# A change to a kernel

A Trainium2 kernel in Tile. Each change is traced through the code before it is run; then its result is given, and at the end why.

## The inputs

From the reference program:

~~~python
D_MODEL = 1024
BATCH = 1
SEQ = 2048
DEPTH = 1
CHUNK = 64
Q_BLOCK = 128
DIFF_HEADS = 4
DIFF_HEAD_DIM = 64
DIFF_V_DIM = 2 * DIFF_HEAD_DIM
DIFF_WIDTH = DIFF_HEADS * DIFF_V_DIM
RET_HEADS = 4
RET_KEY_DIM = 64
RET_V_DIM = 128
RET_WIDTH = RET_HEADS * RET_V_DIM
MIX_WIDTH = DIFF_WIDTH + RET_WIDTH
D_FF = 2816
CONV_WIDTH = 3
EPS = 1e-6
IN_SPLIT = (DIFF_HEADS * 2 * DIFF_HEAD_DIM, DIFF_HEADS * 2 * DIFF_HEAD_DIM, DIFF_WIDTH,
            RET_HEADS * RET_KEY_DIM, RET_HEADS * RET_KEY_DIM, RET_WIDTH, RET_WIDTH)
IN_WIDTH = sum(IN_SPLIT)
kernel_name = "hymba_style_diffattn_retention_convffn"
_first_inputs = setup_inputs
_narrow_inputs = setup_inputs
_drawn_inputs = setup_inputs
def setup_inputs(seed: int = 0) -> dict:
    key = jax.random.key(seed)
    ks = jax.random.split(key, 20)
    nrm = lambda k, shape, s: jax.random.normal(k, shape, jnp.float32) * s
    L = DEPTH
    return {
        "x": nrm(ks[0], (BATCH, SEQ, D_MODEL), 1.0),
        "norm_mix_g": 1.0 + nrm(ks[1], (L, D_MODEL), 0.02),
        "w_in": nrm(ks[2], (L, D_MODEL, IN_WIDTH), D_MODEL ** -0.5),
        "lambda_q1": nrm(ks[3], (L, DIFF_HEAD_DIM), 0.1),
        "lambda_k1": nrm(ks[4], (L, DIFF_HEAD_DIM), 0.1),
        "lambda_q2": nrm(ks[5], (L, DIFF_HEAD_DIM), 0.1),
        "lambda_k2": nrm(ks[6], (L, DIFF_HEAD_DIM), 0.1),
        "diff_subln_g": 1.0 + nrm(ks[7], (L, DIFF_V_DIM), 0.02),
        "ret_gn_g": 1.0 + nrm(ks[8], (L, RET_WIDTH), 0.02),
        "w_out": nrm(ks[9], (L, MIX_WIDTH, D_MODEL), MIX_WIDTH ** -0.5),
        "norm_ffn_g": 1.0 + nrm(ks[10], (L, D_MODEL), 0.02),
        "w_up": nrm(ks[11], (L, D_MODEL, 2 * D_FF), D_MODEL ** -0.5),
        "conv_w": nrm(ks[12], (L, CONV_WIDTH, D_FF), CONV_WIDTH ** -0.5),
        "conv_b": nrm(ks[13], (L, D_FF), 0.02),
        "w_down": nrm(ks[14], (L, D_FF, D_MODEL), D_FF ** -0.5),
        "final_norm_g": 1.0 + nrm(ks[15], (D_MODEL,), 0.02),
    }
def setup_inputs(seed=0):
    import zlib
    import numpy as np
    out = dict(_first_inputs(seed))
    spreads = {}
    factors = {'lambda_q1': 3.863,
     'lambda_k1': 2.802,
     'lambda_q2': 8.0,
     'diff_subln_g': 5.207,
     'ret_gn_g': 7.732,
     'norm_ffn_g': 4.268,
     'conv_b': 6.111,
     'final_norm_g': 2.862}
    for name, (base, spread) in spreads.items():
        noise = np.random.default_rng([zlib.crc32(name.encode()), seed]).standard_normal(out[name].shape)
        drawn = base * np.exp(spread * noise) if base else spread * noise
        out[name] = __import__('jax').numpy.asarray(drawn.astype(out[name].dtype))
    for name, factor in factors.items():
        out[name] = (out[name] * factor).astype(out[name].dtype)
    return out
def setup_inputs(seed=0):
    out = dict(_narrow_inputs(seed))
    wider = {'lambda_q2': 11.7, 'diff_subln_g': 3.31, 'ret_gn_g': 3.36, 'final_norm_g': 3.22}
    for name, times in wider.items():
        mean = out[name].mean()
        out[name] = (mean + times * (out[name] - mean)).astype(out[name].dtype)
    return out
def setup_inputs(seed=0):
    import zlib
    import numpy as np
    out = dict(_drawn_inputs(seed))
    spreads = {}
    factors = {'lambda_q2': 8.0}
    for name, (base, spread) in spreads.items():
        noise = np.random.default_rng([zlib.crc32(name.encode()), seed]).standard_normal(out[name].shape)
        drawn = base * np.exp(spread * noise) if base else spread * noise
        out[name] = __import__('jax').numpy.asarray(drawn.astype(out[name].dtype))
    for name, factor in factors.items():
        out[name] = (out[name] * factor).astype(out[name].dtype)
    return out
~~~

## The kernel

This version passes the check below. Parts that the changes do not touch are left out, as marked.

~~~python
import math
from contextlib import ExitStack
import concourse.bass as bass
import concourse.tile as tile
from concourse import mybir
from concourse.masks import make_identity
from concourse._compat import with_exitstack
F32 = mybir.dt.float32
F32R = mybir.dt.float32r
AF = mybir.ActivationFunctionType
ALU = mybir.AluOpType
PSUM = bass.MemoryType.PSUM
DRAM = bass.MemoryType.DRAM
P = 128
S = 2048
D = 1024
KD = D // P
W = 512
NTG = S // W
DFF = 2816
NC_FF = DFF // P
H = 4
HALF = 1024
EPS = 1e-6
SLOPE = [2.0 ** (-8.0 * (h + 1) / H) for h in range(H)]
LAM_INIT = 0.8 - 0.6 * math.exp(-0.3 * 0)
P0_SHIFT = 11.0 * math.log(2.0)
BIG = 1.0e30
SQ_CLAMP = 2.0 ** 64 - 2.0 ** 40
SQ_SCALE = 2.0 ** -20
SUM_LIMIT = (2.0 ** 128 - 2.0 ** 105) * SQ_SCALE * SQ_SCALE
def f32(ap):
    return ap.bitcast(F32)
@with_exitstack
def block_kernel(ctx: ExitStack, tc: tile.TileContext, x, norm_mix_g, w_in, lq1, lk1, lq2, lk2,
# ... lines 36 to 42 left out
    dram = ctx.enter_context(tc.tile_pool(name="dram", bufs=1, space=DRAM))
    const = ctx.enter_context(tc.tile_pool(name="const", bufs=1))
    small = ctx.enter_context(tc.tile_pool(name="small", bufs=4))
    qk_s = [[dram.tile([2, P, S], F32, name=f"qk_s{t}_{h}") for h in range(H)] for t in range(2)]
    v_s = [dram.tile([2, S, P], F32, name=f"v_s{h}") for h in range(H)]
    rqk_s = [[dram.tile([P, S], F32, name=f"rqk_s{t}_{p}") for p in range(2)] for t in range(2)]
    rv_s = dram.tile([S, W], F32, name="rv_s")
    rg_s = dram.tile([S, W], F32, name="rg_s")
    o_s = [dram.tile([2, P, S], F32, name=f"o_s{h}") for h in range(2 * H)]
    x1_s = [dram.tile([P, D], F32, name=f"x1_s{j}") for j in range(S // P)]
    ident = const.tile([P, P], F32, name="ident")
    make_identity(nc, ident)
    ones = const.tile([P, P], F32, name="ones")
    nc.vector.memset(ones, 1.0)
    sqone = const.tile([P, 1], F32, name="sqone")
    nc.vector.memset(sqone, SQ_SCALE * SQ_SCALE)
    mhalf = const.tile([P, 8], F32, name="mhalf")
    nc.vector.memset(mhalf, -0.5)
    mone = const.tile([P, 1], F32, name="mone")
    nc.vector.memset(mone, -1.0)
    NV = 2 * KD + 4 * NC_FF + 1
    vecs = const.tile([P, NV], F32, name="vecs")
    def turn_vectors(pool, n):
        v_ps = pool.tile([P, W], F32, name="px")
        nc.tensor.transpose(out=v_ps[:, :P], in_=rows, identity=ident)
        nc.vector.tensor_copy(out=vecs[:, n], in_=v_ps[:, n])
    gmix, gffn = vecs[:, 0:KD], vecs[:, KD:2 * KD]
    cb = vecs[:, 2 * KD:2 * KD + NC_FF]
    cw = vecs[:, 2 * KD + NC_FF:2 * KD + 4 * NC_FF].rearrange("p (j c) -> p j c", j=3)
    def rstd_of(ss, n, scale):
        r = small.tile([P, 8], F32, name="rstd", bufs=4)[:, :n]
        nc.gpsimd.tensor_scalar(out=r, in0=ss, scalar1=scale, scalar2=EPS, op0=ALU.mult, op1=ALU.add)
        nc.gpsimd.tensor_tensor(out=r, in0=r, in1=mhalf[:, :n], op=ALU.pow)
        return r
    def norm_tile(xt, pool):
        ss = small.tile([P, 2], F32, name="ss", bufs=8)
        for j in range(2):
            junk = pool.tile([P, W], F32, name="junk", bufs=1)
            nc.scalar.activation(out=junk, in_=xt[:, j * W:(j + 1) * W], func=AF.Square, accum_out=ss[:, j:j + 1])
        nc.gpsimd.tensor_tensor(out=ss[:, 0:1], in0=ss[:, 0:1], in1=ss[:, 1:2], op=ALU.add)
        return rstd_of(ss[:, 0:1], 1, 1.0 / D)
    def transpose_steps(xts, g, hi, lo, psum):
        def step(k):
            ps = psum.tile([P, W], F32, name="px")
            for t in range(4):
                nc.tensor.transpose(out=ps[:, t * P:(t + 1) * P], in_=xts[t][:, k * P:(k + 1) * P], identity=ident)
            nc.scalar.activation(out=hi[:, k, :], in_=ps, func=AF.Identity, scale=g[:, k:k + 1])
            nc.vector.scalar_tensor_tensor(out=lo[:, k, :], in0=ps, scalar=g[:, k:k + 1], in1=f32(hi[:, k, :]),
                                           op0=ALU.mult, op1=ALU.subtract)
        return [(0.44, lambda k=k: step(k)) for k in range(KD)]
    def split(hi, lo, raw, eng=None):
        nc.scalar.copy(out=hi, in_=raw)
        (eng or nc.gpsimd).tensor_tensor(out=lo, in0=raw, in1=f32(hi), op=ALU.subtract)
    def mm3(ps, sh, sl, mh, ml, start, stop):
        nc.tensor.matmul(out=ps, lhsT=sh, rhs=mh, start=start, stop=False)
        nc.tensor.matmul(out=ps, lhsT=sh, rhs=ml, start=False, stop=False)
        nc.tensor.matmul(out=ps, lhsT=sl, rhs=mh, start=False, stop=stop)
    clock = [0.0]
    waiting = []
    class Later:
        def __init__(self, us, fn):
            self.at, self.fn = clock[0] + us, fn
            waiting.append(self)
        def now(self):
            if self.fn is not None:
                fn, self.fn = self.fn, None
                waiting.remove(self)
                fn()
    def issue(step):
        cost, fn = step
        fn()
        clock[0] += cost
        for w in list(waiting):
            if w.at <= clock[0]:
                w.now()
    def settle():
        while waiting:
            waiting[0].now()
    def run(steps):
        for step in steps:
            issue(step)
    def merge(*streams, soon=None, hold=None):
        total = [sum(c for c, _ in st) + 1e-9 for st in streams]
        if soon:
            total = [f * t for f, t in zip(soon, total)]
        done, at_, led = [0.0] * len(streams), [0] * len(streams), []
        while True:
            left_ = [n for n in range(len(streams)) if at_[n] < len(streams[n])]
            if not left_:
                return
            n = min(left_, key=lambda n: (done[n] + 0.5 * streams[n][at_[n]][0]) / total[n])
            traced = nc.cur_bb.bb.instructions
            start = len(traced)
            issue(streams[n][at_[n]])
            if hold is not None:
                pe = [i for i in traced[start:] if i.engine == mybir.EngineType.PE]
                if pe and n == 0:
                    led.append((clock[0], pe[-1]))
                elif pe and n == len(streams) - 1:
                    while len(led) > 1 and led[1][0] <= clock[0] - hold:
                        led.pop(0)
                    if led and led[0][0] <= clock[0] - hold:
                        tc.add_manual_dep(pe[0], led[0][1].name, mybir.DependencyInfo(
                            mybir.DependencyClass.NoSync, mybir.DependencyReason.DATA), reason="issue order")
            done[n] += streams[n][at_[n]][0]
            at_[n] += 1
    def weave(*streams):
        out_ = []
        total = [sum(c for c, _ in st) + 1e-9 for st in streams]
        done, at_ = [0.0] * len(streams), [0] * len(streams)
        while True:
            left_ = [n for n in range(len(streams)) if at_[n] < len(streams[n])]
            if not left_:
                return out_
            n = min(left_, key=lambda n: (done[n] + 0.5 * streams[n][at_[n]][0]) / total[n])
            out_.append(streams[n][at_[n]])
            done[n] += streams[n][at_[n]][0]
            at_[n] += 1
# ... lines 161 to 163 left out
    ps_m = stage_ctx.enter_context(tc.tile_pool(name="ps_m", bufs=2, space=PSUM, side="right"))
    ps_x = left.enter_context(tc.tile_pool(name="ps_x", bufs=2, space=PSUM))
    stage = stage_ctx.enter_context(tc.tile_pool(name="stage", bufs=4, side="right"))
    hA = right.enter_context(tc.tile_pool(name="hA", bufs=1, side="right"))
    wpool = right.enter_context(tc.tile_pool(name="w_in", bufs=9, side="right"))
    CW = 256
    def load_raw(g, q):
        raw = wpool.tile([P, 2, CW], F32, name="raw", bufs=3)
        nc.sync.dma_start(out=raw, in_=w_in[2 * q * P:2 * (q + 1) * P, g * CW:(g + 1) * CW]
                          .rearrange("(k p) c -> p k c", p=P))
        return raw
    def split_w(raws, g, k, eng):
        a = wpool.tile([P, CW], F32R, name="wh")
        b = wpool.tile([P, CW], F32R, name="wl")
        split(a, b, raws[k // 2][:, k % 2, :], eng)
        if k % 2 == 1 and len(raws) < KD // 2:
            raws.append(load_raw(g, len(raws)))
        return a, b
    def norm_load(tg, xp=None):
        xts = []
        for t in range(4):
            xt = (xp or stage).tile([P, D], F32, name="xt" if xp else "st")
            nc.sync.dma_start(out=xt, in_=x[(tg * 4 + t) * P:(tg * 4 + t + 1) * P, :])
            r = norm_tile(xt, stage)
            nc.vector.tensor_scalar(out=xt, in0=xt, scalar1=r, scalar2=None, op0=ALU.mult)
            xts.append(xt)
        return xts
    def norm_steps(tg, pool, hT, psum=None, xp=None):
        steps = []
        def begin():
            xts = norm_load(tg, xp)
            hi = pool.tile([P, KD, W], F32R, name="hh")
            lo = pool.tile([P, KD, W], F32R, name="hl")
            hT[tg] = (hi, lo)
            steps.extend(transpose_steps(xts, gmix, hi, lo, psum or ps_x))
        begin()
        return steps
    def norm_later(tg):
        d = []
        return [(0.01, lambda: d.extend(norm_steps(tg, hA, hT)))] + \
            [(0.44, lambda k=k: d[k][1]()) for k in range(KD)]
    def store_T(g, tg, c, ps):
        ts = slice(tg * W, (tg + 1) * W)
        st = stage.tile([P, D], F32R, name="st")
        if g >= 6:
            nc.scalar.activation(out=f32(st[:, :W]), in_=ps, func=AF.Identity, scale=1.0 if g == 6 else 0.125)
            nc.sync.dma_start(out=rqk_s[g - 6][c][:, ts], in_=f32(st[:, :W]))
        else:
            h = (g % 2) * 2 + c
            sc = -0.125 / SLOPE[h] if g < 2 else 1.0
            nc.scalar.activation(out=st[:, :W], in_=ps, func=AF.Identity, scale=sc)
            def low():
                nc.vector.scalar_tensor_tensor(out=st[:, W:], in0=ps, scalar=sc, in1=f32(st[:, :W]),
                                               op0=ALU.mult, op1=ALU.subtract)
                nc.sync.dma_start(out=qk_s[g // 2][h][:, :, ts].rearrange("l p t -> p l t"),
                                  in_=f32(st).rearrange("p (l t) -> p l t", l=2))
            Later(1.5, low)
    def store_N(g, tt, ps):
        rows = slice(tt * P, (tt + 1) * P)
        st = stage.tile([P, D], F32R, name="st")
        if g < 6:
            nc.scalar.activation(out=st[:, :CW], in_=ps, func=AF.Identity)
            def low():
                nc.vector.tensor_tensor(out=st[:, CW:2 * CW], in0=ps, in1=f32(st[:, :CW]), op=ALU.subtract)
                for j in range(2):
                    nc.sync.dma_start(out=v_s[2 * (g - 4) + j][:, rows, :].rearrange("l t e -> t l e"),
                                      in_=f32(st[:, :2 * CW]).rearrange("p (l h e) -> p l h e", l=2, h=2)[:, :, j, :])
            Later(1.0, low)
        else:
            if g < 10:
                nc.scalar.activation(out=f32(st[:, :CW]), in_=ps, func=AF.Identity)
            else:
                nc.scalar.activation(out=f32(st[:, :CW]), in_=ps, func=AF.Tanh, scale=0.5)
                nc.vector.scalar_tensor_tensor(out=f32(st[:, :CW]), in0=f32(st[:, :CW]), scalar=1.0, in1=ps,
                                               op0=ALU.add, op1=ALU.mult)
            nc.sync.dma_start(out=(rv_s if g < 10 else rg_s)[rows, (g % 2) * CW:(g % 2 + 1) * CW],
                              in_=f32(st[:, :CW]))
    def project_steps(hT, tgs, order, eng, w=None):
        steps = []
        cur = {"w": w, "next": [], "raw": None}
        def unit_steps(n, g, tg, sub, is_first, is_last):
            isT = g in (0, 1, 2, 3, 6, 7)
            def step(k):
                if n == 0 and is_first and k == 0 and cur["w"] is None:
                    raws = [load_raw(g, 0), load_raw(g, 1)]
                    cur["w"] = [split_w(raws, g, kk, eng) for kk in range(KD)]
                if is_first and k == 0 and n + 1 < len(order):
                    cur["raw"] = [load_raw(order[n + 1], 0), load_raw(order[n + 1], 1)]
                hh, hl = hT[tg]
                if k == 0:
                    cur["ps"] = ps_m.tile([P, W], F32, name="pm")
                wh, wl = cur["w"][k]
                if isT:
                    cs = slice(sub * P, (sub + 1) * P)
                    mm3(cur["ps"], wh[:, cs], wl[:, cs], hh[:, k, :], hl[:, k, :], k == 0, k == KD - 1)
                else:
                    hs = slice(sub * P, (sub + 1) * P)
                    mm3(cur["ps"][:, :CW], hh[:, k, hs], hl[:, k, hs], wh, wl, k == 0, k == KD - 1)
                if is_last and n + 1 < len(order):
                    cur["next"].append(split_w(cur["raw"], order[n + 1], k, eng))
                if k == KD - 1:
                    if isT:
                        store_T(g, tg, sub, cur["ps"])
                    else:
                        store_N(g, tg * 4 + sub, cur["ps"][:, :CW])
                    if is_last:
                        cur["w"], cur["next"] = cur["next"], []
            return [(0.65 if isT else 0.33, lambda k=k: step(k)) for k in range(KD)]
        for n, g in enumerate(order):
            units = [(tg, sub) for tg in tgs for sub in range(2 if g in (0, 1, 2, 3, 6, 7) else 4)]
            for u, (tg, sub) in enumerate(units):
                steps += unit_steps(n, g, tg, sub, u == 0, u == len(units) - 1)
        return steps
    tab = left.enter_context(tc.tile_pool(name="tab", bufs=1))
    rt = left.enter_context(tc.tile_pool(name="rt", bufs=1))
    kv = left.enter_context(tc.tile_pool(name="kv", bufs=2))
    hB_ctx = ExitStack()
    hB = hB_ctx.enter_context(tc.tile_pool(name="hB", bufs=1))
    ps_b = hB_ctx.enter_context(tc.tile_pool(name="ps_b", bufs=4, space=PSUM))
    hT = {}
    xn = hB_ctx.enter_context(tc.tile_pool(name="xn", bufs=5))
    scratch = xn.tile([P, D], F32, name="xt")
    rows = scratch[:, :P]
    nc.vector.memset(rows, 0.0)
    nc.scalar.dma_start(out=rows[0:KD, :], in_=norm_mix_g[0].rearrange("(k p) -> k p", p=P))
    steps0 = norm_steps(0, hA, hT, ps_b)
    turn_vectors(ps_b, slice(0, KD))
    raw0 = [load_raw(6, 0), load_raw(6, 1)]
    w0 = [split_w(raw0, 6, k, nc.vector) for k in range(KD)]
    run(steps0)
    B0 = project_steps(hT, [0, 1], [6, 7, 8, 9, 10, 11, 0, 1, 2, 3, 4, 5], nc.vector, w0)
    merge(norm_steps(1, hB, hT, ps_b, xn), B0[:2 * KD])
    B0 = B0[2 * KD:]
    run(B0[:6 * KD])
    B0 = B0[6 * KD:]
    o = KD
    for src, n in ((norm_ffn_g[0], KD), (conv_b[0], NC_FF), (conv_w[0], NC_FF), (conv_w[1], NC_FF),
                   (conv_w[2], NC_FF), (diff_subln_g[0], 1)):
        nc.sync.dma_start(out=rows[o:o + n, :], in_=src.rearrange("(k p) -> k p", p=P))
        o += n
    turn_vectors(ps_b, slice(KD, NV))
    gsub = const.tile([P, 1], F32, name="gsub")
    nc.gpsimd.tensor_scalar(out=gsub, in0=vecs[:, NV - 1:NV], scalar1=1.0 - LAM_INIT, scalar2=0.0,
                            op0=ALU.mult, op1=ALU.add)
    lam4 = scratch[:, P:P + 256].rearrange("p (j c) -> p j c", j=4)
    for j, l in enumerate((lq1, lk1, lq2, lk2)):
        nc.sync.dma_start(out=lam4[:, j, :], in_=l.broadcast_to([P, 64]))
    lprod = scratch[:, 384:512].rearrange("p (j c) -> p j c", j=2)
    lsum = small.tile([P, 2], F32, name="lsum", bufs=1)
    for j in range(2):
        nc.vector.tensor_tensor(out=lprod[:, j, :], in0=lam4[:, 2 * j, :], in1=lam4[:, 2 * j + 1, :], op=ALU.mult)
        nc.vector.tensor_reduce(out=lsum[:, j:j + 1], in_=lprod[:, j, :], axis=mybir.AxisListType.X, op=ALU.add)
    lexp = small.tile([P, 2], F32, name="lexp", bufs=1)
    nc.scalar.activation(out=lexp, in_=lsum, func=AF.Exp)
    neglam = const.tile([P, 1], F32, name="neglam")
    nc.vector.tensor_tensor(out=neglam, in0=lexp[:, 0:1], in1=lexp[:, 1:2], op=ALU.subtract)
    nc.vector.tensor_scalar(out=neglam, in0=neglam, scalar1=LAM_INIT, scalar2=-1.0,
                            op0=ALU.add, op1=ALU.mult)
    OFF = S - P
    dist = tab.tile([P, S], F32, name="dist")
    pin = tc.keep_in_program_order
    nc.gpsimd.iota(dist, pattern=[[1, S]], base=-OFF, channel_multiplier=-1, allow_small_or_imprecise_dtypes=True)
    pin(nc.scalar.activation(out=dist, in_=dist, func=AF.Abs))
    nc.gpsimd.memset(dist[0:64, OFF + 64:OFF + P], BIG)
    lg = [math.log1p(-2.0 ** (-5 - h)) for h in range(4)]
    ikq = xn.tile([P, D], F32, name="xt")[:, :P]
    nc.gpsimd.iota(ikq, pattern=[[1, P]], base=0, channel_multiplier=-1, allow_small_or_imprecise_dtypes=True)
    pin(nc.scalar.activation(out=ikq, in_=ikq, func=AF.Abs))
    irow = xn.tile([P, D], F32, name="xt")[:, :P]
    nc.gpsimd.iota(irow, pattern=[[1, P]], base=1, channel_multiplier=0, allow_small_or_imprecise_dtypes=True)
    icol = tab.tile([P, 1], F32, name="icol")
    nc.gpsimd.iota(icol, pattern=[[0, 1]], base=127, channel_multiplier=-1, allow_small_or_imprecise_dtypes=True)
    dtab = tab.tile([P, 2, 2, P], F32, name="dtab")
    qdec = tab.tile([P, 2, P], F32, name="qdec")
    kdec = tab.tile([P, 2, 2], F32, name="kdec")
# ... lines 339 to 346 left out
    gn = tab.tile([P, 2, 256], F32, name="gn")
    nc.sync.dma_start(out=gn.rearrange("p a b -> p (a b)"), in_=ret_gn_g.broadcast_to([P, W]))
    qbd = [tab.tile([P, 2, 2, P], F32, name=f"qbd{j}") for j in range(2)]
    for j in range(2):
        nc.gpsimd.memset(qbd[j], 0.0)
    gam = tab.tile([P, 2], F32, name="gam")
    state = [tab.tile([P, P], F32, name=f"state{p}") for p in range(2)]
# ... lines 354 to 361 left out
    ps_q = left.enter_context(tc.tile_pool(name="ps_q", bufs=3, space=PSUM))
    ps_o = left.enter_context(tc.tile_pool(name="ps_o", bufs=1, space=PSUM))
    pools = (kv, left.enter_context(tc.tile_pool(name="sp", bufs=5)),
             left.enter_context(tc.tile_pool(name="at", bufs=2)), left.enter_context(tc.tile_pool(name="ob", bufs=1)), 1)
    def retention_steps(units):
        steps = []
        for p, g in units:
            d = {}
            def load(p=p, g=g, d=d):
                rows = slice(g * 256, (g + 1) * 256)
                cs = slice(p * 256, (p + 1) * 256)
                d["qT"] = qT = rt.tile([P, 2, P], F32, name="rqT")
                nc.sync.dma_start(out=qT, in_=rqk_s[0][p][:, rows].rearrange("d (b t) -> d b t", b=2))
                d["kT"] = kT = rt.tile([P, 2, P], F32, name="rkT")
                nc.sync.dma_start(out=kT, in_=rqk_s[1][p][:, rows].rearrange("d (b t) -> d b t", b=2))
                d["v"] = v = rt.tile([P, 2, 256], F32, name="rv")
                nc.sync.dma_start(out=v, in_=rv_s[rows, cs].rearrange("(b t) e -> t b e", b=2))
                d["sg"] = sg = rt.tile([P, 2, 256], F32, name="rg")
                nc.sync.dma_start(out=sg, in_=rg_s[rows, cs].rearrange("(b t) e -> t b e", b=2))
                nc.vector.scalar_tensor_tensor(out=sg, in0=sg, scalar=0.5, in1=gn[:, p:p + 1, :].broadcast_to([P, 2, 256]),
                                               op0=ALU.mult, op1=ALU.mult)
                for j in range(2):
                    js = slice(j * 64, (j + 1) * 64)
                    nc.scalar.copy(out=qbd[0][js, j], in_=qT[js])
                    nc.vector.tensor_tensor(out=qbd[1][js, j], in0=qT[js],
                                            in1=qdec[js, p:p + 1, :].broadcast_to([64, 2, P]), op=ALU.mult)
            def scores(p=p, d=d):
                kT = d["kT"]
                k_ps = ps_x.tile([P, 2, 2, 64], F32, name="px")
                for b in range(2):
                    nc.tensor.transpose(out=k_ps[:, b].rearrange("p j d -> p (j d)"), in_=kT[:, b, :], identity=ident)
                d["kd"] = kd = rt.tile([P, 2, 2, 64], F32, name="rkd")
# ... lines 394 to 396 left out
                d["aT"] = aT = rt.tile([P, 2, 2, P], F32, name="raT")
                s_ps = ps_x.tile([P, 2, 2, P], F32, name="px")
# ... lines 399 to 401 left out
            def block(b, p=p, d=d):
# ... lines 403 to 405 left out
                u_ps = ps_x.tile([P, P], F32, name="px")
# ... lines 407 to 409 left out
                o_ps = ps_x.tile([P, 2, P], F32, name="px")
# ... lines 411 to 416 left out
                if b == 0:
                    d["y"] = rt.tile([P, 2, 2, P], F32, name="ry")
                y = d["y"]
                mv = small.tile([P, 2, 2], F32, name="mv")
                for j in range(2):
                    st6 = small.tile([P, 6], F32, name="st6")
# ... lines 423 to 425 left out
                def norm():
                    for j in range(2):
                        nc.vector.tensor_scalar(out=y[:, b, j, :], in0=o_ps[:, j, :], scalar1=mv[:, j, 0:1],
                                                scalar2=r[:, j:j + 1], op0=ALU.subtract, op1=ALU.mult)
                d["norm"] = Later(3.0, norm)
            def gate(d=d):
                d["norm"].now()
                yf = d["y"].rearrange("p b j e -> p (b j e)")
                nc.vector.tensor_tensor(out=yf, in0=yf, in1=d["sg"].rearrange("p b e -> p (b e)"), op=ALU.mult)
            def store(p=p, g=g, d=d):
                t_ps = ps_x.tile([P, 2, 2, P], F32, name="px")
# ... lines 437 to 439 left out
                stf = stage.tile([P, D], F32R, name="st")
# ... lines 441 to 443 left out
                def low():
                    nc.vector.tensor_tensor(out=st[:, 1], in0=tv, in1=f32(st[:, 0]), op=ALU.subtract)
                    for j in range(2):
                        nc.sync.dma_start(out=o_s[4 + 2 * p + j][:, :, g * 256:(g + 1) * 256].rearrange("l e t -> e l t"),
                                          in_=f32(st[:, :, j, :]))
# ... lines 449 to 453 left out
    def attention_steps(pools, hs, tbs, ahead):
        kv, sp, at, ob, nob = pools
        nk = (tbs[-1] + 1) * W
        heads, pairs = {}, []
        def load_head(h):
            kst = []
            for i in range(2):
                kt = kv.tile([P, S], F32R, name="kst", bufs=3)[:, :nk]
# ... lines 462 to 466 left out
            for c in range(nk // W):
                for l in range(2):
                    t = kv.tile([P, 4, P], F32R, name="v", bufs=8)
# ... lines 470 to 472 left out
        def load_q(d):
            h, b0 = d["h"], d["b0"]
            d["q"] = []
            for i in range(2):
                for l in range(2):
                    qt = kv.tile([P, 256], F32R, name=f"q{i}{l}")
                    for u in range(2):
                        nc.sync.dma_start(out=f32(qt[u * 64:(u + 1) * 64, :]),
                                          in_=qk_s[0][h][l, i * 64:(i + 1) * 64, b0 * P:b0 * P + 256])
                    d["q"].append(qt)
# ... lines 483 to 487 left out
        def score_steps(n, t):
# ... lines 489 to 494 left out
            def step(i, k0):
                grp = d["grp"]
                if i == 0 and k0 == 0:
                    if t == 0 and d["j"] == 0:
                        grp["sum0"] = small.tile([P, 4], F32, name="sum0")
                        grp["ssum"] = small.tile([P, 4], F32, name="ssum")
# ... lines 501 to 504 left out
                if k0 == 0:
                    if nk > HALF:
                        loc[i] = sp.tile([P, S], F32, name="s")
                    elif i == 0:
                        both = sp.tile([P, S], F32, name="s")
# ... lines 510 to 513 left out
                ps = ps_q.tile([P, W], F32, name="pq")
# ... lines 515 to 517 left out
                m2 = small.tile([P, 1], F32, name="m", bufs=8)
# ... lines 519 to 526 left out
                if i == 0:
                    mb = small.tile([P, 1], F32, name="mb")
# ... lines 529 to 532 left out
                sum1 = small.tile([P, 1], F32, name="sum1")
                nc.scalar.activation(out=s[:, :nkt], in_=s[:, :nkt], func=AF.Exp, bias=m2, scale=-1.0, accum_out=sum1)
                rs1 = small.tile([P, 1], F32, name="rs1")
# ... lines 536 to 541 left out
                def differ(c):
                    cs = slice(c * W, min((c + 1) * W, nkt))
                    nc.vector.scalar_tensor_tensor(out=s0[:, cs], in0=s1[:, cs], scalar=rs1, in1=s0[:, cs],
                                                   op0=ALU.mult, op1=ALU.add)
# ... lines 546 to 548 left out
        def value_steps(n):
            d = pairs[n]
            nb = d["b0"] + 2
            loc = {}
            def turn(kp):
                for t in range(2):
                    for later in d["a"][t][1][:kp // 2 + 1]:
                        later.now()
                a_ps = ps_q.tile([P, 2, 2, P], F32, name="pq")
                for u in range(2):
                    for t in range(2):
                        kb = 2 * kp + u
                        nc.tensor.transpose(out=a_ps[:, u, t, :], in_=d["a"][t][0][:, kb * P:(kb + 1) * P], identity=ident)
                ah = at.tile([P, 2, 256], F32R, name="ah")
                al = at.tile([P, 2, 256], F32R, name="al")
                apf = a_ps.rearrange("p u t q -> p u (t q)")
                nc.scalar.copy(out=ah, in_=apf)
                loc[kp] = (ah, al, apf)
            def low(kp):
                ah, al, apf = loc[kp]
                nc.vector.tensor_tensor(out=al, in0=apf, in1=f32(ah), op=ALU.subtract)
            def product(kp):
                if kp == 0:
                    loc["o"] = ps_o.tile([P, 256], F32, name="o_ps")
                vt = heads[d["h"]][1]
                ah, al, _ = loc[kp]
                for u in range(2):
                    kb = 2 * kp + u
                    mm3(loc["o"], vt[0][kb], vt[1][kb], ah[:, u, :], al[:, u, :], kb == 0, kb == nb - 1)
            def close():
                grp = d["grp"]
                if n >= nob and "sums" in pairs[n - nob]:
                    pairs[n - nob]["sums"].now()
                while d["j"] == 0 and len(last_finish) >= nob:
                    last_finish.pop(0).now()
                if d["j"] == 0:
                    grp["oT"] = ob.tile([P, W], F32, name="oT")
                qs = slice(d["j"] * 256, (d["j"] + 1) * 256)
                nc.scalar.copy(out=grp["oT"][:, qs], in_=loc["o"])
                d["sq"] = sq = ob.tile([P, 256], F32, name="sq")
                nc.vector.tensor_scalar(out=sq, in0=loc["o"], scalar1=SQ_CLAMP, scalar2=-SQ_CLAMP,
                                        op0=ALU.min, op1=ALU.max)
                nc.gpsimd.tensor_tensor(out=sq, in0=sq, in1=sq, op=ALU.mult)
                d["sums"] = Later(6.0, lambda: sums(n))
            half_ = nb // 2
            st = []
            lead = LEAD
            for kp in range(min(lead, half_)):
                st += [(0.44, lambda kp=kp: turn(kp)), (0.01, lambda kp=kp: low(kp))]
            for kp in range(half_):
                if kp + lead < half_:
                    st.append((0.44, lambda kp=kp: turn(kp + lead)))
                st.append((0.65, lambda kp=kp: product(kp)))
                if kp + lead < half_:
                    st.append((0.01, lambda kp=kp: low(kp + lead)))
            st.append((0.01, close))
            return st
        def sums(n):
            d = pairs[n]
            ss_ps = ps_x.tile([P, 2], F32, name="px")
            for t in range(2):
                nc.tensor.matmul(out=ss_ps[:, t:t + 1], lhsT=d["sq"][:, t * P:(t + 1) * P], rhs=sqone,
                                 start=True, stop=True)
            nc.vector.tensor_copy(out=d["grp"]["ssum"][:, 2 * d["j"]:2 * d["j"] + 2], in_=ss_ps)
            if d["j"] == 0:
                return
            grp = d["grp"]
            rc = small.tile([P, 4], F32, name="rc")
            nc.vector.reciprocal(out=rc, in_=grp["sum0"])
            tt = small.tile([P, 4], F32, name="tt")
            nc.vector.tensor_tensor(out=tt, in0=grp["ssum"], in1=rc, op=ALU.mult)
            nc.vector.tensor_tensor(out=tt, in0=tt, in1=rc, op=ALU.mult)
            ok = small.tile([P, 4], F32, name="ok")
            nc.gpsimd.tensor_scalar(out=ok, in0=tt, scalar1=SUM_LIMIT, scalar2=None, op0=ALU.is_lt)
            nc.gpsimd.tensor_scalar(out=tt, in0=tt, scalar1=SUM_LIMIT, scalar2=0.0, op0=ALU.min, op1=ALU.max)
            f = rstd_of(tt, 4, 1.0 / (P * SQ_SCALE * SQ_SCALE))
            nc.gpsimd.tensor_tensor(out=rc, in0=rc, in1=ok, op=ALU.mult)
            nc.gpsimd.tensor_tensor(out=f, in0=f, in1=rc, op=ALU.mult)
            grp["dg"] = []
            while last_finish:
                last_finish.pop(0).now()
            for t in range(4):
                dg = ob.tile([P, P], F32, name="dg", bufs=4)
                nc.gpsimd.tensor_scalar(out=dg, in0=ident, scalar1=f[:, t:t + 1], scalar2=0.0,
                                        op0=ALU.mult, op1=ALU.add)
                grp["dg"].append(dg)
            last_finish.append(Later(13.0, lambda: finish(n)))
        def finish(n):
            d = pairs[n]
            grp, h, tb = d["grp"], d["h"], d["tb"]
            b_ps = ps_x.tile([P, W], F32, name="px")
            for t in range(4):
                nc.tensor.matmul(out=b_ps[:, t * P:(t + 1) * P], lhsT=ones, rhs=grp["dg"][t], start=True, stop=True)
            oT = grp["oT"]
            nc.vector.scalar_tensor_tensor(out=oT, in0=b_ps, scalar=gsub, in1=oT, op0=ALU.mult, op1=ALU.mult)
            stf = stage.tile([P, D], F32R, name="st")
            st = stf.rearrange("p (l t) -> p l t", l=2)
            split(st[:, 0, :], st[:, 1, :], oT, nc.vector if tbs[-1] == 3 else None)
            nc.sync.dma_start(out=o_s[h][:, :, tb * W:(tb + 1) * W].rearrange("l e t -> e l t"), in_=f32(st))
        def begin():
            load_head(hs[0])
            load_q(pairs[0])
        N = len(pairs)
        steps = [(0.01, begin)] + score_steps(0, 0) + score_steps(0, 1)
        if N > 1:
            steps += score_steps(1, 0)
        for n in range(N):
            during, after = [], []
            if n + 1 < N:
                during = score_steps(n + 1, 1)
            if n + 2 < N:
                sc = score_steps(n + 2, 0)
                during, after = during + sc[:len(sc) // 2], sc[len(sc) // 2:]
            steps += weave(value_steps(n), during) + after
        return steps
    def out_proj_steps(todo):
        steps = []
        cur = {"w": [], "next": [], "raw": []}
        def load_raw_o(n):
            k = len(cur["raw"])
            raw = wo.tile([P, W], F32, name="wraw", bufs=2)
            nc.sync.dma_start(out=raw, in_=w_out[k * P:(k + 1) * P, n * W:(n + 1) * W])
            cur["raw"].append(raw)
        def split_o(n, k):
            a = wo.tile([P, W], F32R, name="woh", bufs=8)
            b = wo.tile([P, W], F32R, name="wol", bufs=8)
            split(a, b, cur["raw"][k], nc.vector if k % 2 else nc.gpsimd)
            if len(cur["raw"]) < 2 * H:
                load_raw_o(n)
            return a, b
        def load_o(n, tt):
            rows = slice(tt * P, (tt + 1) * P)
            oh = wo.tile([P, 2, 2 * H, P], F32R, name="oh")
            for k in range(2 * H):
                nc.sync.dma_start(out=f32(oh[:, :, k, :]), in_=o_s[k][:, :, rows].rearrange("l e t -> e l t"))
            xt = wo.tile([P, W], F32, name="xt", bufs=XB)
            nc.sync.dma_start(out=xt[:, :W], in_=x[rows, n * W:(n + 1) * W])
            return oh, xt
        def step(u, k):
            n, tt = todo[u]
            change = u + 1 < len(todo) and todo[u + 1][0] != n
            if k == 0:
                if u == 0:
                    for _ in range(2):
                        load_raw_o(n)
                    cur["o"] = load_o(n, tt)
                    cur["w"] = [split_o(n, kk) for kk in range(2 * H)]
                if change:
                    cur["raw"], cur["next"] = [], []
                    for _ in range(2):
                        load_raw_o(todo[u + 1][0])
                cur["ps"] = ps_m.tile([P, W], F32, name="pm")
                if u + 1 < len(todo):
                    cur["on"] = load_o(*todo[u + 1])
            oh, xt = cur["o"]
            wh, wl = cur["w"][k]
            mm3(cur["ps"], oh[:, 0, k, :], oh[:, 1, k, :], wh, wl, k == 0, k == 2 * H - 1)
            if change:
                cur["next"].append(split_o(todo[u + 1][0], k))
            if k == 2 * H - 1:
                nc.vector.tensor_tensor(out=xt[:, :W], in0=cur["ps"], in1=xt[:, :W], op=ALU.add)
                nc.sync.dma_start(out=x1_s[tt][:, n * W:(n + 1) * W], in_=xt[:, :W])
                if u + 1 < len(todo):
                    cur["o"] = cur["on"]
                if change:
                    cur["w"] = cur["next"]
        return [(0.65, lambda u=u, k=k: step(u, k)) for u in range(len(todo)) for k in range(2 * H)]
    DIFF_FIRST = [0, 1, 2, 3, 4, 5, 6, 7, 8, 9, 10, 11]
    SOON, AH1, LEAD = (1.0, 1.0, 1.0), 1, 2
    XB = 2
    H1, H2, H3 = 10.0, None, 5.0
    SOON2, SOON3 = (1.0, 1.0, 1.0), (1.0, 1.0, 1.0)
    merge(attention_steps(pools, range(H), [0, 1], AH1), retention_steps([(p, g) for g in range(4) for p in range(2)]),
          project_steps(hT, [2], DIFF_FIRST, nc.gpsimd) + norm_later(3), soon=SOON, hold=H1)
    merge(attention_steps(pools, range(H), [2], 2), retention_steps([(p, g) for g in range(4, 6) for p in range(2)]),
          project_steps(hT, [3], DIFF_FIRST, nc.gpsimd), soon=SOON2, hold=H2)
    settle()
    right.close()
    wo_ctx = ExitStack()
    wo = wo_ctx.enter_context(tc.tile_pool(name="wo", bufs=2, side="right"))
    outp = out_proj_steps([(0, t) for t in range(12)] + [(1, t) for t in range(16)] + [(0, t) for t in range(12, 16)])
    n_side = 21 * 2 * H
    merge(attention_steps(pools, range(H), [3], 2), retention_steps([(p, g) for g in range(6, 8) for p in range(2)]),
          outp[:n_side], soon=SOON3, hold=H3)
    settle()
    left.close()
    fA = ctx.enter_context(tc.tile_pool(name="fA", bufs=1))
    fw = ctx.enter_context(tc.tile_pool(name="fw", bufs=3))
    ps_t = ctx.enter_context(tc.tile_pool(name="ps_t4", bufs=2, space=PSUM))
    gfin = fA.tile([P, D], F32, name="gfin")
    nc.sync.dma_start(out=gfin, in_=final_norm_g.rearrange("(l d) -> l d", l=1).broadcast_to([P, D]))
    halo = fA.tile([P, NC_FF, 2], F32, name="halo")
    nc.vector.memset(halo, 0.0)
    def h2T_steps(half):
        steps, res = [], []
        for tg in range(2):
            d = {}
            def begin(tg=tg, d=d):
                ys = []
                for t in range(4):
                    y = fA.tile([P, D], F32, name="y", bufs=4)
                    nc.sync.dma_start(out=y, in_=x1_s[half * 8 + 4 * tg + t])
                    r = norm_tile(y, fA)
                    nc.vector.tensor_scalar(out=y, in0=y, scalar1=r, scalar2=None, op0=ALU.mult)
                    ys.append(y)
                hi = fA.tile([P, KD, W], F32R, name="h2h", bufs=2)
                lo = fA.tile([P, KD, W], F32R, name="h2l", bufs=2)
                res.append((hi, lo))
                d["steps"] = transpose_steps(ys, gffn, hi, lo, ps_t)
            steps.append((0.01, begin))
            steps += [(0.44, lambda k=k, d=d: d["steps"][k][1]()) for k in range(KD)]
        return steps, res
    def up_w(half, c, eng=None):
        ws = []
        for part in range(2):
            raw = fw.tile([P, D], F32, name="raw")
            col = part * DFF + c * P
            nc.sync.dma_start(out=raw.rearrange("p (k c) -> p k c", k=KD),
                              in_=w_up[:, col:col + P].rearrange("(k p) c -> p k c", p=P))
            a = fw.tile([P, KD, P], F32R, name="wh")
            b = fw.tile([P, KD, P], F32R, name="wl")
            split(a.rearrange("p k c -> p (k c)"), b.rearrange("p k c -> p (k c)"), raw, eng)
            ws.append((a, b))
        return ws
# ... lines 773 to 778 left out
    fa = ctx.enter_context(tc.tile_pool(name="fa", bufs=2))
    ps_u = ctx.enter_context(tc.tile_pool(name="ps_u", bufs=2, space=PSUM))
    ps_d = ctx.enter_context(tc.tile_pool(name="ps_d", bufs=2, space=PSUM))
    G = 2
    def down_w(c):
        raw = fw.tile([P, D], F32, name="raw")
        nc.sync.dma_start(out=raw, in_=w_down[c * P:(c + 1) * P, :])
        a = fa.tile([P, D], F32R, name="dh")
        b = fa.tile([P, D], F32R, name="dl")
        split(a, b, raw)
        return a, b
    def up_steps(half, c, h2, gs, ds):
        d = {}
        def step(tg, part, k):
            if tg == 0 and part == 0 and k == 0:
                d["ws"] = ahead_w.pop((half, c), None) or up_w(half, c)
                d["g"] = (fa.tile([P, HALF], F32R, name="gh"), fa.tile([P, HALF], F32R, name="gl"))
                gs.append(d["g"])
                d["prev"] = halo[:, c, :]
            if k == 0:
                d[part] = ps_u.tile([P, W], F32, name="pa" if part == 0 else "pb")
# ... lines 800 to 805 left out
            if part == 0:
                pa = d[0]
                asb = fa.tile([P, W + 2], F32, name="asb")
# ... lines 809 to 811 left out
                cv = d["cv"] = fa.tile([P, W], F32, name="cv")
# ... lines 813 to 828 left out
    def down_steps(half, c0, gs, ds, x1):
        last = c0 + G >= NC_FF
        cur = {}
        def step(tt, n, q):
            rows = slice(tt * P, (tt + 1) * P)
            ns = slice(n * W, (n + 1) * W)
            if q == 0:
                cur["ps"] = ps_d.tile([P, W], F32, name="pd")
# ... lines 837 to 840 left out
            nc.vector.tensor_tensor(out=x1[tt][:, ns], in0=cur["ps"], in1=x1[tt][:, ns], op=ALU.add)
# ... lines 842 to 850 left out
    def load_x1(half):
        x1 = []
        for tt in range(8):
            x1.append(fa.tile([P, D], F32, name="x1", bufs=8))
            nc.sync.dma_start(out=x1[tt], in_=x1_s[half * 8 + tt])
        return x1
# ... lines 857 to 880 left out
_INS = ['x', 'norm_mix_g', 'w_in', 'lambda_q1', 'lambda_k1', 'lambda_q2', 'lambda_k2', 'diff_subln_g',
        'ret_gn_g', 'w_out', 'norm_ffn_g', 'w_up', 'conv_w', 'conv_b', 'w_down', 'final_norm_g']
def kernel(**inputs):
# ... lines 884 to 888 left out
    for name in _INS:
        a = _np.ascontiguousarray(inputs[name])
        arrays[f"in_{name}_dram"] = a
        args.append(nc.dram_tensor(f"in_{name}_dram", a.shape, mybir.dt.from_np(a.dtype), kind="ExternalInput").ap())
    args.append(nc.dram_tensor("out_0_dram", (1, S, D), F32, kind="ExternalOutput").ap())
# ... lines 894 to 898 left out
~~~

## The check

Each version is built for the chip and then run in the instruction-level simulator with its race detector on. The run must end, and the outputs must be finite and agree with the reference within bounds. A version can fail by a data race, a semaphore race, a deadlock, NaN or inf, wrong values, a read of memory that it has not written, or a refusal by the build. The simulator fills memory that was never written with NaN and refuses most reads of bytes that still belong to an earlier tile. Tile gives a tile its slot at its first write; tiles of one tag take their slots in the order in which the code first writes them, while other ready work may be reordered; a deadlock over slots is found when the kernel is built.

## Change 1, to the kernel above

~~~diff
--- before.py
+++ after.py
@@ -52,8 +52,6 @@
     x1_s = [dram.tile([P, D], F32, name=f"x1_s{j}") for j in range(S // P)]
     ident = const.tile([P, P], F32, name="ident")
     make_identity(nc, ident)
-    ones = const.tile([P, P], F32, name="ones")
-    nc.vector.memset(ones, 1.0)
     sqone = const.tile([P, 1], F32, name="sqone")
     nc.vector.memset(sqone, SQ_SCALE * SQ_SCALE)
     mhalf = const.tile([P, 8], F32, name="mhalf")
@@ -179,29 +177,31 @@
         if k % 2 == 1 and len(raws) < KD // 2:
             raws.append(load_raw(g, len(raws)))
         return a, b
-    def norm_load(tg, xp=None):
-        xts = []
+    def norm_load(tg, tiles):
         for t in range(4):
-            xt = (xp or stage).tile([P, D], F32, name="xt" if xp else "st")
-            nc.sync.dma_start(out=xt, in_=x[(tg * 4 + t) * P:(tg * 4 + t + 1) * P, :])
-            r = norm_tile(xt, stage)
-            nc.vector.tensor_scalar(out=xt, in0=xt, scalar1=r, scalar2=None, op0=ALU.mult)
-            xts.append(xt)
-        return xts
-    def norm_steps(tg, pool, hT, psum=None, xp=None):
-        steps = []
-        def begin():
-            xts = norm_load(tg, xp)
-            hi = pool.tile([P, KD, W], F32R, name="hh")
-            lo = pool.tile([P, KD, W], F32R, name="hl")
-            hT[tg] = (hi, lo)
-            steps.extend(transpose_steps(xts, gmix, hi, lo, psum or ps_x))
-        begin()
-        return steps
-    def norm_later(tg):
-        d = []
-        return [(0.01, lambda: d.extend(norm_steps(tg, hA, hT)))] + \
-            [(0.44, lambda k=k: d[k][1]()) for k in range(KD)]
+            nc.sync.dma_start(out=tiles[t], in_=x[(tg * 4 + t) * P:(tg * 4 + t + 1) * P, :])
+            r = norm_tile(tiles[t], stage)
+            nc.vector.tensor_scalar(out=tiles[t], in0=tiles[t], scalar1=r, scalar2=None, op0=ALU.mult)
+        return tiles
+    def norm_steps(tg, pool, hT, psum, xp, name="xt"):
+        xts = norm_load(tg, [xp.tile([P, D], F32, name=name) for t in range(4)])
+        hi = pool.tile([P, KD, W], F32R, name="hh")
+        lo = pool.tile([P, KD, W], F32R, name="hl")
+        hT[tg] = (hi, lo)
+        return transpose_steps(xts, gmix, hi, lo, psum)
+    def norm_later(tg, pool, hT, xp):
+        d = {}
+        def load():
+            both = [xp.tile([P, 2 * D], F32, name="s") for t in range(2)]
+            d["x"] = norm_load(tg, [both[t // 2][:, t % 2 * D:(t % 2 + 1) * D] for t in range(4)])
+        def turn(k):
+            if k == 0:
+                hi = pool.tile([P, KD, W], F32R, name="hh")
+                lo = pool.tile([P, KD, W], F32R, name="hl")
+                hT[tg] = (hi, lo)
+                d["steps"] = transpose_steps(d["x"], gmix, hi, lo, ps_x)
+            d["steps"][k][1]()
+        return [(0.01, load)], [(0.44, lambda k=k: turn(k)) for k in range(KD)]
     def store_T(g, tg, c, ps):
         ts = slice(tg * W, (tg + 1) * W)
         st = stage.tile([P, D], F32R, name="st")
@@ -286,7 +286,7 @@
     rows = scratch[:, :P]
     nc.vector.memset(rows, 0.0)
     nc.scalar.dma_start(out=rows[0:KD, :], in_=norm_mix_g[0].rearrange("(k p) -> k p", p=P))
-    steps0 = norm_steps(0, hA, hT, ps_b)
+    steps0 = norm_steps(0, hA, hT, ps_b, stage, "st")
     turn_vectors(ps_b, slice(0, KD))
     raw0 = [load_raw(6, 0), load_raw(6, 1)]
     w0 = [split_w(raw0, 6, k, nc.vector) for k in range(KD)]
@@ -623,22 +623,19 @@
             nc.gpsimd.tensor_scalar(out=tt, in0=tt, scalar1=SUM_LIMIT, scalar2=0.0, op0=ALU.min, op1=ALU.max)
             f = rstd_of(tt, 4, 1.0 / (P * SQ_SCALE * SQ_SCALE))
             nc.gpsimd.tensor_tensor(out=rc, in0=rc, in1=ok, op=ALU.mult)
-            nc.gpsimd.tensor_tensor(out=f, in0=f, in1=rc, op=ALU.mult)
-            grp["dg"] = []
+            ff = small.tile([P, 4], F32, name="ff")
+            nc.gpsimd.tensor_tensor(out=ff, in0=f, in1=rc, op=ALU.mult)
+            grp["f"] = ff
             while last_finish:
                 last_finish.pop(0).now()
-            for t in range(4):
-                dg = ob.tile([P, P], F32, name="dg", bufs=4)
-                nc.gpsimd.tensor_scalar(out=dg, in0=ident, scalar1=f[:, t:t + 1], scalar2=0.0,
-                                        op0=ALU.mult, op1=ALU.add)
-                grp["dg"].append(dg)
             last_finish.append(Later(13.0, lambda: finish(n)))
         def finish(n):
             d = pairs[n]
             grp, h, tb = d["grp"], d["h"], d["tb"]
             b_ps = ps_x.tile([P, W], F32, name="px")
             for t in range(4):
-                nc.tensor.matmul(out=b_ps[:, t * P:(t + 1) * P], lhsT=ones, rhs=grp["dg"][t], start=True, stop=True)
+                nc.tensor.transpose(out=b_ps[:, t * P:(t + 1) * P], in_=grp["f"][:, t:t + 1].broadcast_to([P, P]),
+                                    identity=ident)
             oT = grp["oT"]
             nc.vector.scalar_tensor_tensor(out=oT, in0=b_ps, scalar=gsub, in1=oT, op0=ALU.mult, op1=ALU.mult)
             stf = stage.tile([P, D], F32R, name="st")
@@ -661,11 +658,12 @@
                 during, after = during + sc[:len(sc) // 2], sc[len(sc) // 2:]
             steps += weave(value_steps(n), during) + after
         return steps
-    def out_proj_steps(todo):
+    def out_proj_steps(todo, whole):
+        ks = [0, 1, 2, 4, 5, 6, 7, 3]
         steps = []
         cur = {"w": [], "next": [], "raw": []}
         def load_raw_o(n):
-            k = len(cur["raw"])
+            k = ks[len(cur["raw"])]
             raw = wo.tile([P, W], F32, name="wraw", bufs=2)
             nc.sync.dma_start(out=raw, in_=w_out[k * P:(k + 1) * P, n * W:(n + 1) * W])
             cur["raw"].append(raw)
@@ -676,11 +674,13 @@
             if len(cur["raw"]) < 2 * H:
                 load_raw_o(n)
             return a, b
-        def load_o(n, tt):
+        def load_part(oh, tt, k):
+            nc.sync.dma_start(out=f32(oh[:, :, k, :]), in_=o_s[k][:, :, tt * P:(tt + 1) * P].rearrange("l e t -> e l t"))
+        def load_o(n, tt, parts):
             rows = slice(tt * P, (tt + 1) * P)
             oh = wo.tile([P, 2, 2 * H, P], F32R, name="oh")
-            for k in range(2 * H):
-                nc.sync.dma_start(out=f32(oh[:, :, k, :]), in_=o_s[k][:, :, rows].rearrange("l e t -> e l t"))
+            for k in parts:
+                load_part(oh, tt, k)
             xt = wo.tile([P, W], F32, name="xt", bufs=XB)
             nc.sync.dma_start(out=xt[:, :W], in_=x[rows, n * W:(n + 1) * W])
             return oh, xt
@@ -691,18 +691,20 @@
                 if u == 0:
                     for _ in range(2):
                         load_raw_o(n)
-                    cur["o"] = load_o(n, tt)
+                    cur["o"] = load_o(n, tt, ks)
                     cur["w"] = [split_o(n, kk) for kk in range(2 * H)]
                 if change:
                     cur["raw"], cur["next"] = [], []
                     for _ in range(2):
                         load_raw_o(todo[u + 1][0])
                 cur["ps"] = ps_m.tile([P, W], F32, name="pm")
+                if u == whole:
+                    load_part(cur["o"][0], tt, ks[-1])
                 if u + 1 < len(todo):
-                    cur["on"] = load_o(*todo[u + 1])
+                    cur["on"] = load_o(*todo[u + 1], ks if u + 1 != whole else ks[:-1])
             oh, xt = cur["o"]
             wh, wl = cur["w"][k]
-            mm3(cur["ps"], oh[:, 0, k, :], oh[:, 1, k, :], wh, wl, k == 0, k == 2 * H - 1)
+            mm3(cur["ps"], oh[:, 0, ks[k], :], oh[:, 1, ks[k], :], wh, wl, k == 0, k == 2 * H - 1)
             if change:
                 cur["next"].append(split_o(todo[u + 1][0], k))
             if k == 2 * H - 1:
@@ -716,18 +718,21 @@
     DIFF_FIRST = [0, 1, 2, 3, 4, 5, 6, 7, 8, 9, 10, 11]
     SOON, AH1, LEAD = (1.0, 1.0, 1.0), 1, 2
     XB = 2
+    XL = 24
     H1, H2, H3 = 10.0, None, 5.0
     SOON2, SOON3 = (1.0, 1.0, 1.0), (1.0, 1.0, 1.0)
+    p2 = project_steps(hT, [2], DIFF_FIRST, nc.gpsimd)
+    n3a, n3b = norm_later(3, hA, hT, pools[1])
     merge(attention_steps(pools, range(H), [0, 1], AH1), retention_steps([(p, g) for g in range(4) for p in range(2)]),
-          project_steps(hT, [2], DIFF_FIRST, nc.gpsimd) + norm_later(3), soon=SOON, hold=H1)
+          p2[:-XL] + n3a + p2[-XL:] + n3b, soon=SOON, hold=H1)
     merge(attention_steps(pools, range(H), [2], 2), retention_steps([(p, g) for g in range(4, 6) for p in range(2)]),
           project_steps(hT, [3], DIFF_FIRST, nc.gpsimd), soon=SOON2, hold=H2)
     settle()
     right.close()
     wo_ctx = ExitStack()
     wo = wo_ctx.enter_context(tc.tile_pool(name="wo", bufs=2, side="right"))
-    outp = out_proj_steps([(0, t) for t in range(12)] + [(1, t) for t in range(16)] + [(0, t) for t in range(12, 16)])
-    n_side = 21 * 2 * H
+    outp = out_proj_steps([(0, t) for t in range(12)] + [(1, t) for t in range(16)] + [(0, t) for t in range(12, 16)], 24)
+    n_side = 24 * 2 * H
     merge(attention_steps(pools, range(H), [3], 2), retention_steps([(p, g) for g in range(6, 8) for p in range(2)]),
           outp[:n_side], soon=SOON3, hold=H3)
     settle()
~~~

### Trace

1. Hunks in order.
 - `ones` and its memset go.
 - `norm_load` takes a list of tiles, and `norm_steps` requires `psum` and `xp`. `norm_later` is split into `load` (two `s` tiles from `xp`) and `turn(k)` (`hh`, `hl`, `px`).
 - The first `norm_steps(0, …)` names `stage, "st"`.
 - `sums` writes a new tile `ff` in `small`; the four `dg` tiles go. `finish` uses four transposes of a broadcast column.
 - `out_proj_steps` visits `ks = [0,1,2,4,5,6,7,3]`, and unit `whole` = 24 loads part 3 late.
 - The driver places `n3a` 24 steps before the end of `p2`; `n_side` becomes 192.

2. `ones`: the printed use was `lhsT=ones` in `finish`, which is replaced. The other printed matmuls use `sqone` or data. Left-out lines could name it, and nothing is guessed about them. The same holds for lines 354 to 361, which may build `hT[2]` with the changed signatures.

3. `norm_steps(0, hA, hT, ps_b, stage, "st")` makes four `[P, D]` F32 tiles of tag `st`, as the old `(xp or stage)` did. The printed call for group 1 passes `ps_b, xn`, which fits. Old and new bodies run DMA, `norm_tile`, in-place multiply, `hh`, `hl`, transposes. The name `st` equals the old default, so the tag is unchanged.

4. Slices in `load`: `t % 2 * D` is 0, 1024, 0, 1024 and the end is 1024, 2048, 1024, 2048, on `both[0]`, `both[0]`, `both[1]`, `both[1]`. Each `s` tile is 2·1024 = 2048 columns, the same as `[P, S]` in `score_steps`, so the tag does not grow. Every byte the transposes read is filled by the four loads of x and then scaled. `n3a` is traced before `n3b`, so `d["x"]` exists at `turn(0)`.

5. `hh` and `hl` for group 3 in `hA` (bufs 1): does their write precede the last read of group 2? `turn(0)` is in `n3b`, after all of `p2[-XL:]`, so the slot wait falls on matmuls already traced. `hT[3]` is set before the second merge's `project_steps` runs. Closed by the order `p2[:-XL] + n3a + p2[-XL:] + n3b`.

6. Slots of `s`: five in all, with two now held by the norm. In the first merge nk = 1024, so `nk > HALF` is false and one tile serves both maps of a block row. While value(n) runs, up to five tiles may be wanted: two of n, two of n+1, one of n+2. Can the loss of two make a cycle?
 - Place: `p2` costs about 126 µs and `n3b` 3.5. The last 24 steps of group 11 cost 24·0.33 = 7.9. So `n3a` comes near 91% of the side stream and attention is near its last pairs, around 13 to 15 of 0 to 15. The hidden score costs leave the exact place open.
 - Take it at pair 14 (nb 6, three `turn`s if the order is head, group, half). Held: 14a, 14b, 15a, N1, N2. The tile of 15b waits for 14.
 - Releasing 14 needs its three turns, which take `pq` slots (3) in code order. `weave` gives roughly turn0, score, turn1, turn2, score. One stuck score holds one `pq`; two remain for the turns, whose copy and subtract do not need 15b. Pair 14 therefore releases.

7. The same one pair earlier: 13a, 13b, 14a, N1, N2 held, with 14b waiting. Pair 13 has nb 4 and two turns; the order is about turn0, score, score, turn1. Two stuck scores hold two `pq`, and the third slot carries turn0 and then turn1. Pair 13 releases, feeding 14b and 15a. Conversely, N1 and N2 may themselves wait for pair 13 or 14, whose release does not need the norm. The norm is released by the `n3b` transposes, which need `px`. Earlier `px` users (`sums`, `finish`, retention) are not fed by the norm. No cycle appears, and the second merge's tiles come after `n3b` in code order.

8. `hold=H1` adds edges from a side PE instruction to an attention PE instruction at least 10 µs older on the trace clock. An `n3b` transpose may thus wait for pair 14 or 15, but step 6 shows these advance on 14's release. The edges point backward in the trace.

9. `finish`: a transpose gives out[m, n] = in[n, m] = f[n], since every column of the broadcast holds f. The old form gave sum over k of 1·diag(f)[k, n] = f[n]. The layouts agree. The operand is SBUF fp32, partition step one row, free step 0; the output is fp32 in PSUM. The Trainium skill's PSUM page says fp32 output is TensorE's rule and transposes write the input dtype, and that four 128×128 transposes packed into one bank are fine because nothing accumulates. `identity=ident` is full 128×128. A repeated read with step 0 stays inside the 512-byte-or-smaller row.

10. `ff` lifetime: written in `sums(n)` when j is 1, read in `finish(n)`. Its tag has four buffers, and `while last_finish: … now()` drains the previous group before the next is appended. So at most two live. Keeping the factor out of `rstd` avoids that shared tag. Its space is smaller than the removed `dg` and `ones`. Both inputs `f` and `rc` are written just before on gpsimd, in SBUF.

11. `ks` pairing: `load_raw_o` reads weight row block `ks[len(raw)]`, `split_o(n, k)` takes `raw[k]`, and `mm3` pairs `oh[:, 0, ks[k], :]` with `cur["w"][k]`. First k=0 is block 0 with 0; k=3 is 4 with 4; k=7 is 3 with 3. Start and stop remain k 0 and 7. At the changes (u = 11 and 27) `raw` is reset and refilled to eight. Only the summation order alters.

12. Unit 24 is todo[24] = (1, 12), tokens 1536 to 1663, written by the third merge's attention. Unit 23 at k=0 (step 184 of 192) loads its parts 0,1,2,4,5,6,7. Are these traced as written?
 - Retention 4 to 7 needs g = 6, the first two of four units, about half way plus a short `Later`.
 - Head 2 is pair 5. `close(6)` forces `sums(5)` and, since j is 0, pops `finish(5)`. After it only value(7) remains: nb 16, 8·1.1 = 8.8 µs. The side has 4.2% left at that point, so `close(6)` precedes it if attention totals below about 211 µs. Value steps total about 66. The hidden scores would need over 9 µs per row block, against eight chunks of roughly 0.5 each. Beyond that, the 6 and 13 µs timers alone would likely have fired.

13. Part 3: `settle()` runs `sums(7)` and then `finish(7)`, so `o_s[3]` is written before unit 24 starts. `load_part(cur["o"][0], tt, ks[-1])` fills `oh[:, :, 3, :]`, which k=7 reads. At unit 23 k=7, `cur["o"] = cur["on"]` makes this the right tile. Unit 25 onward loads all eight after the settle. Units 0 to 23 use tiles 0 to 11, already stored. The use of `outp[n_side:]` is left out.

14. No fault follows from the printed lines. The riskiest access is the early read of `o_s[2]` for tile 12, closed by `last_finish.pop(0).now()` in `close(6)`; next is the borrowing of two `s` slots, closed by the free `pq` slot. The remaining doubt lies in hidden step costs and left-out callers. The forecast is a pass.

Verdict before the run: it passes the check (chance of passing: 82 in 100).

### Result

The version passed the check.

## Why change 1 passed

A near version produced NaN or inf:

~~~text
NonfiniteError: o_s3_84 has 32768 nan elements, 100%
~~~

From that version to this one:

~~~diff
--- before.py
+++ after.py
@@ -659,5 +659,5 @@
             steps += weave(value_steps(n), during) + after
         return steps
-    def out_proj_steps(todo):
+    def out_proj_steps(todo, whole):
         ks = [0, 1, 2, 4, 5, 6, 7, 3]
         steps = []
@@ -675,9 +675,11 @@
                 load_raw_o(n)
             return a, b
-        def load_o(n, tt):
+        def load_part(oh, tt, k):
+            nc.sync.dma_start(out=f32(oh[:, :, k, :]), in_=o_s[k][:, :, tt * P:(tt + 1) * P].rearrange("l e t -> e l t"))
+        def load_o(n, tt, parts):
             rows = slice(tt * P, (tt + 1) * P)
             oh = wo.tile([P, 2, 2 * H, P], F32R, name="oh")
-            for k in ks:
-                nc.sync.dma_start(out=f32(oh[:, :, k, :]), in_=o_s[k][:, :, rows].rearrange("l e t -> e l t"))
+            for k in parts:
+                load_part(oh, tt, k)
             xt = wo.tile([P, W], F32, name="xt", bufs=XB)
             nc.sync.dma_start(out=xt[:, :W], in_=x[rows, n * W:(n + 1) * W])
@@ -690,5 +692,5 @@
                     for _ in range(2):
                         load_raw_o(n)
-                    cur["o"] = load_o(n, tt)
+                    cur["o"] = load_o(n, tt, ks)
                     cur["w"] = [split_o(n, kk) for kk in range(2 * H)]
                 if change:
@@ -697,6 +699,8 @@
                         load_raw_o(todo[u + 1][0])
                 cur["ps"] = ps_m.tile([P, W], F32, name="pm")
+                if u == whole:
+                    load_part(cur["o"][0], tt, ks[-1])
                 if u + 1 < len(todo):
-                    cur["on"] = load_o(*todo[u + 1])
+                    cur["on"] = load_o(*todo[u + 1], ks if u + 1 != whole else ks[:-1])
             oh, xt = cur["o"]
             wh, wl = cur["w"][k]
@@ -728,5 +732,5 @@
     wo_ctx = ExitStack()
     wo = wo_ctx.enter_context(tc.tile_pool(name="wo", bufs=2, side="right"))
-    outp = out_proj_steps([(0, t) for t in range(12)] + [(1, t) for t in range(16)] + [(0, t) for t in range(12, 16)])
+    outp = out_proj_steps([(0, t) for t in range(12)] + [(1, t) for t in range(16)] + [(0, t) for t in range(12, 16)], 24)
     n_side = 24 * 2 * H
     merge(attention_steps(pools, range(H), [3], 2), retention_steps([(p, g) for g in range(6, 8) for p in range(2)]),
~~~

The place most likely to break was the read of `o_s[3]` for token tile 12. In `todo`, unit 24 is `(1, 12)`, tokens 1536 to 1663, which the third merge's attention writes. Units prefetch: step 23·8 = 184 traces unit 24's loads, and `n_side` = 192 puts it inside that merge.

`o_s[3]` is stored by `finish(7)`. `close(7)` only registers `Later(6.0, …)`, and `sums(7)` then registers `Later(13.0, …)`, so with attention's last steps close to the side stream's end the store is left to `settle()`.

The version splits the load. `ks if u + 1 != whole else ks[:-1]` leaves part 3 out, and `load_part(cur["o"][0], tt, ks[-1])` issues it at unit 24, k = 0. That step is in `outp[n_side:]`, which can run only after the `settle()` that directly follows the merge.

The near version loaded all of `ks` at step 184. Its message counts 32768 NaN elements in `o_s3`: 2·128·128, exactly one `load_part` slice, and the lines that differ move only unit 24's load of part 3, so the reader is this load. It was traced before the writer, and Tile orders a read only behind writes already traced. The rule comes from the code's trace order; the message, with the checker's NaN fill, confirms it.

On a chip. No chip run of this version is shown, and a pass in the simulator leaves that open.

The trace in hindsight. Step 13 decided it: `settle()` runs `sums(7)` and `finish(7)` before unit 24, and `load_part` fills the tile held in `cur["o"]`.

Step 12 rested on hidden score costs, and its condition of about 211 µs is sufficient, not exact: `merge` ranks by half a step more, (119.6 + 0.325)/124.8, which allows about 225 µs. The pass shows that part 2 was written in time. The near run points the same way: its loads read part 2 before part 3, yet the message names only `o_s3`.

Steps 6 and 7 guessed at left-out score lines for the `s` and `pq` slots; the pass settles that this build has no deadlock there. Step 14 ranked part 2 above part 3, the read that the near version broke.

To carry over. When more prefetching steps are moved into a merged phase, find the trace position of each prefetch (not of its use) and check that the last producer's deferred store is traced before it; a store left to `settle()` comes too late.
